# Choice of the first heavy expert in the MoE phase, and the start-up order of items and row preparation for the first expert pair

A Trainium2 kernel in Tile, reviewed for correctness before it was run.

## The reference

~~~python
import jax, jax.numpy as jnp
from jax import lax
import numpy as np
D_MODEL = 1024
BATCH = 1
SEQ = 2048
DEPTH = 1
CONV_CH = D_MODEL
CONV_K = 3
GMLP_CH = D_MODEL
GMLP_GROUPS = 8
GMLP_GROUP_CH = GMLP_CH // GMLP_GROUPS
CHUNK = 128
MEM_LEN = 256
XA_HEADS = 4
XA_HEAD_DIM = D_MODEL // XA_HEADS
XA_WIDTH = XA_HEADS * XA_HEAD_DIM
N_BRANCH = 3
W_IN_SIZES = (CONV_CH, CONV_CH, CONV_CH, GMLP_CH, GMLP_CH, XA_WIDTH, N_BRANCH * D_MODEL)
W_IN_COLS = sum(W_IN_SIZES)
W_IN_SPLITS = tuple(int(s) for s in np.cumsum(W_IN_SIZES)[:-1])
N_EXPERTS = 32
TOP_K = 4
D_FF = D_MODEL
SWIGLU_LIMIT = 7.0
SWIGLU_ALPHA = 1.702
LN_EPS = 1e-5
DEEPNORM_ALPHA = (2 * DEPTH) ** 0.25
DEEPNORM_BETA = (8 * DEPTH) ** -0.25
kernel_name = "hybrid_conv_gmlp_xattn_moe_deepnorm"
def layer_norm(x, g, b):
    xf = x.astype(jnp.float32)
    mu = jnp.mean(xf, axis=-1, keepdims=True)
    xc = xf - mu
    var = jnp.mean(xc * xc, axis=-1, keepdims=True)
    y = xc * lax.rsqrt(var + LN_EPS) * g.astype(jnp.float32) + b.astype(jnp.float32)
    return y.astype(x.dtype)
def causal_depthwise_conv(u, w):
    c = u.shape[-1]
    return lax.conv_general_dilated(
        u, w[:, None, :].astype(u.dtype), window_strides=(1,),
        padding=((CONV_K - 1, 0),), dimension_numbers=("NWC", "WIO", "NWC"),
        feature_group_count=c)
def gmlp_spatial_gate(u, v, ws, bias, ln_g, ln_b):
    bsz, seq, _ = v.shape
    v = layer_norm(v, ln_g, ln_b)
    v = v.reshape(bsz, seq // CHUNK, CHUNK, GMLP_GROUPS, GMLP_GROUP_CH)
    ws_causal = jnp.tril(ws)
    f = jnp.einsum("gts,bnsgc->bntgc", ws_causal.astype(v.dtype), v)
    f = f + bias.T[None, None, :, :, None].astype(v.dtype)
    return u * f.reshape(bsz, seq, GMLP_CH)
def memory_cross_attention(q, mem_n, w_kv):
    bsz, seq, _ = q.shape
    k, v = jnp.split(mem_n @ w_kv, 2, axis=-1)
    q = q.reshape(bsz, seq, XA_HEADS, XA_HEAD_DIM)
    k = k.reshape(bsz, MEM_LEN, XA_HEADS, XA_HEAD_DIM)
    v = v.reshape(bsz, MEM_LEN, XA_HEADS, XA_HEAD_DIM)
    scores = jnp.einsum("bshd,bmhd->bhsm", q, k).astype(jnp.float32) * (XA_HEAD_DIM ** -0.5)
    probs = jax.nn.softmax(scores, axis=-1).astype(v.dtype)
    o = jnp.einsum("bhsm,bmhd->bshd", probs, v)
    return o.reshape(bsz, seq, XA_WIDTH)
def token_mix(h, mem_n, w_in, b_gate, conv_w, gmlp_ws, gmlp_b, gmlp_ln_g, gmlp_ln_b,
              w_kv, w_conv_proj, w_gmlp_proj, w_xa_proj, w_out):
    z = h @ w_in
    cb, cc, ch, gu, gv, q, gates = jnp.split(z, W_IN_SPLITS, axis=-1)
    y_conv = cb * causal_depthwise_conv(cc * ch, conv_w)
    y_gmlp = gmlp_spatial_gate(jax.nn.gelu(gu), jax.nn.gelu(gv), gmlp_ws, gmlp_b, gmlp_ln_g, gmlp_ln_b)
    y_xa = memory_cross_attention(q, mem_n, w_kv)
    g_conv, g_gmlp, g_xa = jnp.split(jax.nn.sigmoid(gates + b_gate), N_BRANCH, axis=-1)
    merged = (g_conv * (y_conv @ w_conv_proj)
              + g_gmlp * (y_gmlp @ w_gmlp_proj)
              + g_xa * (y_xa @ w_xa_proj))
    return merged @ w_out
def moe_ffn(h, w_router, b_router, w_gate_up, b_gate_up, w_down, b_down):
    bsz, seq, d = h.shape
    n_tok = bsz * seq
    hf = h.reshape(n_tok, d)
    logits = (hf @ w_router + b_router).astype(jnp.float32)
    top_vals, top_idx = lax.top_k(logits, TOP_K)
    gate = jax.nn.softmax(top_vals, axis=-1).astype(h.dtype)
    expert_flat = top_idx.reshape(-1)
    order = jnp.argsort(expert_flat)
    sorted_expert = expert_flat[order]
    sorted_token = order // TOP_K
    group_sizes = jnp.bincount(expert_flat, length=N_EXPERTS).astype(jnp.int32)
    xs = hf[sorted_token]
    gu = lax.ragged_dot(xs, w_gate_up, group_sizes) + b_gate_up[sorted_expert]
    g_lin, u_lin = jnp.split(gu, 2, axis=-1)
    g_lin = jnp.minimum(g_lin, SWIGLU_LIMIT)
    u_lin = jnp.clip(u_lin, -SWIGLU_LIMIT, SWIGLU_LIMIT)
    act = (u_lin + 1) * (g_lin * jax.nn.sigmoid(SWIGLU_ALPHA * g_lin))
    eo = lax.ragged_dot(act, w_down, group_sizes) + b_down[sorted_expert]
    eo = eo * gate.reshape(-1)[order][:, None]
    y = jnp.zeros_like(hf).at[sorted_token].add(eo)
    return y.reshape(bsz, seq, d)
def setup_inputs(seed: int = 0) -> dict:
    key = jax.random.key(seed)
    ks = jax.random.split(key, 28)
    L = DEPTH
    beta = DEEPNORM_BETA
    def nrm(k, shape, scale):
        return jax.random.normal(k, shape, jnp.float32) * scale
    w_k = nrm(ks[11], (L, D_MODEL, XA_WIDTH), D_MODEL ** -0.5)
    w_v = nrm(ks[12], (L, D_MODEL, XA_WIDTH), D_MODEL ** -0.5 * beta)
    return {
        "x": nrm(ks[0], (BATCH, SEQ, D_MODEL), 1.0),
        "mem": nrm(ks[1], (BATCH, MEM_LEN, D_MODEL), 1.0),
        "w_in": nrm(ks[2], (L, D_MODEL, W_IN_COLS), D_MODEL ** -0.5),
        "b_gate": nrm(ks[3], (L, N_BRANCH * D_MODEL), 0.01),
        "conv_w": nrm(ks[4], (L, CONV_K, CONV_CH), CONV_K ** -0.5),
        "gmlp_ws": nrm(ks[5], (L, GMLP_GROUPS, CHUNK, CHUNK), CHUNK ** -0.5),
        "gmlp_b": 1.0 + nrm(ks[6], (L, GMLP_GROUPS, CHUNK), 0.01),
        "gmlp_ln_g": 1.0 + nrm(ks[7], (L, GMLP_CH), 0.01),
        "gmlp_ln_b": nrm(ks[8], (L, GMLP_CH), 0.01),
        "mem_ln_g": 1.0 + nrm(ks[9], (L, D_MODEL), 0.01),
        "mem_ln_b": nrm(ks[10], (L, D_MODEL), 0.01),
        "w_kv": jnp.concatenate([w_k, w_v], axis=-1),
        "w_conv_proj": nrm(ks[13], (L, CONV_CH, D_MODEL), CONV_CH ** -0.5 * beta),
        "w_gmlp_proj": nrm(ks[14], (L, GMLP_CH, D_MODEL), GMLP_CH ** -0.5 * beta),
        "w_xa_proj": nrm(ks[15], (L, XA_WIDTH, D_MODEL), XA_WIDTH ** -0.5 * beta),
        "w_out": nrm(ks[16], (L, D_MODEL, D_MODEL), D_MODEL ** -0.5 * beta),
        "ln1_g": 1.0 + nrm(ks[17], (L, D_MODEL), 0.01),
        "ln1_b": nrm(ks[18], (L, D_MODEL), 0.01),
        "w_router": nrm(ks[19], (L, D_MODEL, N_EXPERTS), D_MODEL ** -0.5),
        "b_router": nrm(ks[20], (L, N_EXPERTS), 0.01),
        "w_gate_up": nrm(ks[21], (L, N_EXPERTS, D_MODEL, 2 * D_FF), D_MODEL ** -0.5 * beta),
        "b_gate_up": nrm(ks[22], (L, N_EXPERTS, 2 * D_FF), 0.01),
        "w_down": nrm(ks[23], (L, N_EXPERTS, D_FF, D_MODEL), D_FF ** -0.5 * beta),
        "b_down": nrm(ks[24], (L, N_EXPERTS, D_MODEL), 0.01),
        "ln2_g": 1.0 + nrm(ks[25], (L, D_MODEL), 0.01),
        "ln2_b": nrm(ks[26], (L, D_MODEL), 0.01),
    }
def reference(x, mem, w_in, b_gate, conv_w, gmlp_ws, gmlp_b, gmlp_ln_g, gmlp_ln_b,
              mem_ln_g, mem_ln_b, w_kv, w_conv_proj, w_gmlp_proj, w_xa_proj, w_out,
              ln1_g, ln1_b, w_router, b_router, w_gate_up, b_gate_up, w_down, b_down,
              ln2_g, ln2_b):
    for l in range(DEPTH):
        mem_n = layer_norm(mem, mem_ln_g[l], mem_ln_b[l])
        mix = token_mix(x, mem_n, w_in[l], b_gate[l], conv_w[l], gmlp_ws[l], gmlp_b[l],
                        gmlp_ln_g[l], gmlp_ln_b[l], w_kv[l], w_conv_proj[l],
                        w_gmlp_proj[l], w_xa_proj[l], w_out[l])
        x = layer_norm(DEEPNORM_ALPHA * x + mix, ln1_g[l], ln1_b[l])
        ffn = moe_ffn(x, w_router[l], b_router[l], w_gate_up[l], b_gate_up[l],
                      w_down[l], b_down[l])
        x = layer_norm(DEEPNORM_ALPHA * x + ffn, ln2_g[l], ln2_b[l])
    return x
_first_inputs = setup_inputs
def setup_inputs(seed=0):
    import zlib
    import numpy as np
    out = dict(_first_inputs(seed))
    spreads = {}
    factors = {'mem': 4.752,
     'b_gate': 8.0,
     'gmlp_b': 200.0,
     'gmlp_ln_g': 200.0,
     'gmlp_ln_b': 200.0,
     'mem_ln_g': 8.0,
     'mem_ln_b': 30.864,
     'w_kv': 4.105,
     'w_xa_proj': 4.451,
     'ln1_g': 17.857,
     'ln1_b': 16.828,
     'b_router': 24.666,
     'b_gate_up': 26.643,
     'b_down': 149.746,
     'ln2_g': 176.835,
     'ln2_b': 176.633,
     'conv_w': 3.252,
     'w_conv_proj': 3.237}
    for name, (base, spread) in spreads.items():
        noise = np.random.default_rng([zlib.crc32(name.encode()), seed]).standard_normal(out[name].shape)
        drawn = base * np.exp(spread * noise) if base else spread * noise
        out[name] = __import__('jax').numpy.asarray(drawn.astype(out[name].dtype))
    for name, factor in factors.items():
        out[name] = (out[name] * factor).astype(out[name].dtype)
    return out
_narrow_inputs = setup_inputs
def setup_inputs(seed=0):
    out = dict(_narrow_inputs(seed))
    wider = {'gmlp_b': 3.77, 'gmlp_ln_g': 5.46, 'gmlp_ln_b': 6.01, 'ln2_g': 6.31, 'ln2_b': 6.31}
    for name, times in wider.items():
        mean = out[name].mean()
        out[name] = (mean + times * (out[name] - mean)).astype(out[name].dtype)
    return out
_drawn_inputs = setup_inputs
def setup_inputs(seed=0):
    import zlib
    import numpy as np
    out = dict(_drawn_inputs(seed))
    spreads = {}
    factors = {}
    for name, (base, spread) in spreads.items():
        noise = np.random.default_rng([zlib.crc32(name.encode()), seed]).standard_normal(out[name].shape)
        drawn = base * np.exp(spread * noise) if base else spread * noise
        out[name] = __import__('jax').numpy.asarray(drawn.astype(out[name].dtype))
    for name, factor in factors.items():
        out[name] = (out[name] * factor).astype(out[name].dtype)
    return out
~~~

## The kernel before

This version passed the check below.

Parts that the change does not touch are left out, as marked.

~~~python
from contextlib import ExitStack
import concourse.bass as bass
import concourse.tile as tile
from concourse import mybir
from concourse.bass import ds
from concourse.masks import make_identity
from concourse._compat import with_exitstack
F32 = mybir.dt.float32
F32R = mybir.dt.float32r
BF16 = mybir.dt.bfloat16
I32 = mybir.dt.int32
U32 = mybir.dt.uint32
AF = mybir.ActivationFunctionType
ALU = mybir.AluOpType
AX = mybir.AxisListType
PSUM = bass.MemoryType.PSUM
P = 128
D = 1024
KT = D // P
SEQ = 2048
TC = 512
NCHUNK = SEQ // TC
NT = SEQ // P
TT = TC // P
NE = 32
TOPK = 4
MEM = 256
HEADS = 4
HD = 256
UC = 256
NU = D // UC
EPS = 1e-5
ALPHA = 2.0 ** 0.25
LIMIT = 7.0
MT = 5
DUMMY = MT * P
NROW = SEQ + DUMMY
LW = 32
LU = SEQ // P + 1
LSH = 12
NBLK = SEQ * TOPK // P + NE
CAPS = (552, 532, 476, 460, 416, 372, 344, 332, 324, 308, 304, 300, 288, 284, 272, 260,
        216, 212, 208, 196, 188, 188, 184, 176, 176, 160, 112, 104, 96, 80, 64, 52)
HALF = NE // 2
FILL = 16
LAST = 2
FIRST = HALF - 1
HEAVY = [FIRST] + [r for r in range(HALF) if r not in (FIRST, LAST)] + [LAST]
ORDER = tuple(r for i in range(HALF) for r in (NE - 1 - i, HEAVY[i]))
COL_CB, COL_CC, COL_CH, COL_GU, COL_GV, COL_Q, COL_G = (i * D for i in range(7))
class Kern:
    def __init__(self, ctx, tc, a, out, dbg=None):
        self.ctx, self.tc, self.nc, self.a, self.out, self.dbg = ctx, tc, tc.nc, a, out, dbg or {}
        self.items = []
        self.bg = []
        self.qt = []
        self.post = []
        self.scat = None
        self.loaded = False
        self.gq = []
    def split(self, hi, lo, src):
        self.nc.scalar.activation(hi, src, AF.Copy)
        self.nc.vector.tensor_tensor(lo, src, hi.bitcast(F32), ALU.subtract)
    def load_unit(self, src):
        i, self.nraw = self.nraw, (self.nraw + 1) % self.wraws
        wp, tag, bufs = (self.wp, "", 2) if i < 2 else (self.wp2, "2", self.wraws - 2)
        raw = wp.tile([P, KT, UC], F32, tag="raw" + tag, name="raw", bufs=bufs)
        if isinstance(src, tuple):
            self.nc.sync.dma_start(raw, src[0].src(*src[1:]))
        else:
            src = src.rearrange("(k p) c -> p k c", p=P)
            n = KT if self.loaded else KT // 2
            self.loaded = True
            for k in range(0, KT, n):
                self.nc.sync.dma_start(raw[:, k : k + n, :], src[:, k : k + n, :])
        return raw
    def half_unit(self):
        i, self.nhalf = self.nhalf, (self.nhalf + 1) % self.whalves
        wp, tag, bufs = (self.wp, "", 3) if i < 3 else (self.wp2, "2", self.whalves - 3)
        hi = wp.tile([P, KT // 2, UC], F32R, tag="whi" + tag, name="whi", bufs=bufs)
        lo = wp.tile([P, KT // 2, UC], F32R, tag="wlo" + tag, name="wlo", bufs=bufs)
        return hi, lo
    def split_half(self, raw, q):
        hi, lo = self.half_unit()
        self.split(hi, lo, raw[:, q * 4 : q * 4 + 4, :])
        return hi, lo
    def item(self, src, pe, epi=None, split=None, ahead=0):
        self.items.append((src, pe, epi, split or self.split_half, ahead))
    def run_items(self, first=None):
        items, self.items = self.items, []
        n = len(items)
        raws, parts = {}, {}
        wi = [i for i in range(n) if items[i][0] is not None]
        nl = ns = 0
        def load(upto):
            nonlocal nl
            while nl < min(upto, len(wi)):
                raws[wi[nl]] = self.load_unit(items[wi[nl]][0])
                nl += 1
        self.load_ahead = load
        def split(upto):
            nonlocal ns
            while ns < min(upto, 2 * len(wi)):
                load(ns // 2 + self.wraws)
                i = wi[ns // 2]
                parts.setdefault(i, []).append(items[i][3](raws[i], ns % 2))
                if ns % 2:
                    raws.pop(i)
                ns += 1
        load(first or self.wraws)
        if first is None:
            split(2)
        done = 0
        for i in range(n):
            if items[i][0] is not None:
                done += 1
                split(2 * done + self.whalves - 3 + min(items[i][4], 0))
                load(ns // 2 + self.wraws)
                split(2 * done + max(2, self.whalves - 2) + items[i][4])
            ps = items[i][1](parts.pop(i, None))
            post, self.post = self.post, []
            for f in post:
# ... lines 123 to 133 left out
    def mm_ch(self, parts, xh, xl, n, name="mm"):
        ps = self.pp.tile([P, 2, 512], F32, tag="mm", name=name)
# ... lines 136 to 150 left out
    def mm_tok(self, parts, xh, xl, name="mt"):
        ps = self.pp.tile([P, TT, UC], F32, tag="mm", name=name)
# ... lines 153 to 168 left out
    def rstd(self, pool, v, n, name, m=P):
        ve = self.nc.vector
        if n == 1:
            h = pool.tile([P, n], F32, tag=f"hv{n}", name="hv_" + name, bufs=2)[:m]
            ve.tensor_scalar(h, v, -0.5, -0.5 * EPS, ALU.mult, ALU.add)
            y = pool.tile([P, n], F32, tag=f"y{n}", name="y_" + name, bufs=2)[:m]
            s = pool.tile([P, n], F32, tag=f"s{n}", name="s_" + name, bufs=2)[:m]
# ... lines 176 to 181 left out
        hv = pool.tile([P, n], F32, tag=f"hv{n}", name="hv_" + name, bufs=2)[:m]
        ve.tensor_scalar(hv, v, EPS, None, ALU.add)
        y = pool.tile([P, n], F32, tag=f"y{n}", name="y_" + name, bufs=2)[:m]
        s = pool.tile([P, n], F32, tag=f"s{n}", name="s_" + name, bufs=2)[:m]
# ... lines 186 to 193 left out
    def ln_stats(self, pool, x, mv, name, m=P):
        ve = self.nc.vector
        st = pool.tile([P, 2, 6], F32, tag="st", name="st_" + name, bufs=2)[:m]
# ... lines 197 to 205 left out
    def constants(self):
# ... lines 207 to 209 left out
        raw = self.pa.tile([n, P], F32, tag="u", name="crows", bufs=1)
# ... lines 211 to 215 left out
        self.chan = cp.tile([P, n], F32, name="chan")
# ... lines 217 to 225 left out
    def phase_a(self):
# ... lines 227 to 231 left out
        self.cp = self.ctx.enter_context(tc.tile_pool(name="const", bufs=1))
        self.ident = self.cp.tile([P, P], F32, name="ident")
        make_identity(nc, self.ident)
        self.wp = self.ctx.enter_context(tc.tile_pool(name="wp", bufs=1))
        self.whalves, self.nhalf = 3, 0
        self.wraws, self.nraw = 2, 0
        with ExitStack() as c2:
            self.pa = pa = c2.enter_context(tc.tile_pool(name="pa", bufs=1))
            self.sm = c2.enter_context(tc.tile_pool(name="sm", bufs=1))
            self.pm = c2.enter_context(tc.tile_pool(name="pm", bufs=1))
            self.pg = c2.enter_context(tc.tile_pool(name="pg", bufs=1))
            self.pp = c2.enter_context(tc.tile_pool(name="pp", bufs=3, space=PSUM))
            self.pt = c2.enter_context(tc.tile_pool(name="pt", bufs=2, space=PSUM))
            self.wst = pa.tile([P, KT, 2, P], F32R, name="wst")
            self.b2 = pa.tile([P, KT, P], F32, name="b2")
            self.halo = pa.tile([P, KT, 2], F32, name="halo")
            self.bst = self.pg.tile([3 * NE, D], F32R, name="bst")
            self.gtt = self.pg.tile([3 * NE, TC], F32R, name="gtt")
            self.wr = pa.tile([P, KT, 2, NE], F32R, name="wr")
            self.sel2 = pa.tile([2 * NE, NE], F32, name="sel2")
            nc.vector.tensor_tensor(self.sel2, self.ident[: 2 * NE, :NE], self.ident[: 2 * NE, NE : 2 * NE], ALU.add)
            self.brt = pa.tile([P, NE], F32, name="brt")
# ... lines 254 to 276 left out
    def slot(self, tag):
        h = self.pa.tile([P, KT, TC], F32R, tag=tag + "h", name=tag + "h")
        l = self.pa.tile([P, KT, TC], F32R, tag=tag + "l", name=tag + "l")
        return h, l
    def tr_psum(self, name):
        return self.pt.tile([P, 512], F32, tag="tr", name=name)
    def load_x(self, c, eng=None):
        self.xm = self.pa.tile([P, TT, D], F32, tag="big", name="xm")
# ... lines 285 to 292 left out
    def setup_tasks(self):
        nc, a, pa = self.nc, self.a, self.pa
        te, ve, se, gp = nc.tensor, nc.vector, nc.scalar, nc.gpsimd
        S = {}
        def load_mem():
            S["m"] = pa.tile([P, TT, D], F32, tag="Bh", name="mr")
# ... lines 299 to 301 left out
        def mem_ln(t):
            m = S["m"]
            mv = self.sm.tile([P, 2], F32, tag="mv", name="mvm", bufs=2)
# ... lines 305 to 307 left out
        def mem_tr(k):
            if k == 0:
                mt = self.pm.tile([P, 2, KT, MEM], F32R, tag="M", name="memT")
# ... lines 311 to 320 left out
        def load_ws():
            S["w"] = pa.tile([P, KT, P], F32, tag="t4", name="wsr", bufs=2)
            gp.dma_start(S["w"], a["gmlp_ws"][0].rearrange("g t s -> t g s"))
            gp.affine_select(S["w"], S["w"], [[0, KT], [-1, P]], ALU.is_ge, 0.0, base=0, channel_multiplier=1)
            wrt = S["wr"] = pa.tile([P, KT, NE], F32, tag="u", name="wrt", bufs=1)
            gp.dma_start(wrt, a["w_router"][0].rearrange("(k p) e -> p k e", p=P))
            self.bcast_row(self.brt, a["b_router"][0])
        def ws_wr():
            self.split(self.wr[:, :, 0, :], self.wr[:, :, 1, :], S["wr"])
            S["f"] = pa.tile([P, KT, P], F32, tag="t4", name="wsf", bufs=2)
            S["o"] = pa.tile([P, P], F32, tag="u", name="ones", bufs=1)
            ve.memset(S["o"], 1.0)
            S["gb"] = pa.tile([P, KT, P], F32, tag="acc", name="gb")
# ... lines 334 to 345 left out
        def load_bias():
            bd = S["bd"] = pa.tile([3 * NE, D], F32, tag="acc", name="bd")
            for i in range(3):
                gp.dma_start(bd[i * NE : i * NE + NE, :], a["b_down"][0])
        def bias():
# ... lines 351 to 353 left out
            bl = pa.tile([3 * NE, D], F32, tag="t4", name="bl", bufs=2)
# ... lines 355 to 359 left out
    def setup_items(self):
# ... lines 361 to 372 left out
        def q_load(h):
            if h == 0:
                wq["raw"] = pa.tile([P, 2, KT, HD], F32, tag="big", name="wqr")
            nc.gpsimd.dma_start(wq["raw"][:, h % 2], a["w_in"][0][:, COL_Q + h * HD : COL_Q + h * HD + HD].rearrange("(k p) c -> p k c", p=P))
        def q_tr(h, i):
            if i == 0:
                wq[h] = self.pm.tile([P, 2, 2, D], F32R, tag="M", name="wqT")
# ... lines 380 to 386 left out
        def q_mm(h, i):
            t = wq[h]
            c4, c2 = divmod(i, 2)
            if c2 == 0:
                wq["s"] = pa.tile([P, 4, HD], F32, tag="t4", name="mstage", bufs=2)
# ... lines 392 to 405 left out
        def v_pe(j):
            def pe(parts):
                for h2 in range(2):
                    stage = pa.tile([P, 4, UC], F32, tag="t4", name="vstage", bufs=2)
                    hi, lo = parts[h2]
                    for hh in range(2):
                        h = 2 * h2 + hh
                        ps = self.pp.tile([P, 2, 512], F32, tag="mm", name="mvv")
# ... lines 414 to 429 left out
    def routing_init(self):
# ... lines 431 to 434 left out
        lt = pa.tile([P, NE // 2, LU, 2], I32, tag="t4", name="lt", bufs=2)
        gp.memset(lt, 0.0)
        for t in range(0, LU, MT):
            n = min(MT, LU - t)
            gp.iota(lt[:, :, t : t + n, 0], [[0, NE // 2], [P, n]], base=SEQ, channel_multiplier=1)
        lv = self.lists.rearrange("(e p t) w -> p e (t w)", e=NE, p=P)
        for h in range(2):
            gp.dma_start(lv[:, h * NE // 2 : (h + 1) * NE // 2, : 2 * LU], lt.rearrange("p e t w -> p e (t w)"))
        z = pa.tile([P, D], F32, tag="acc", name="z")
# ... lines 444 to 448 left out
        self.iota_e = cp.tile([P, NE], F32, name="iota_e")
        gp.iota(self.iota_e, [[1, NE]], base=0, channel_multiplier=0, allow_small_or_imprecise_dtypes=True)
        self.lower = cp.tile([P, P], BF16, name="lower")
        self.ones_b = cp.tile([P, P], BF16, name="ones_b")
        ve.memset(self.ones_b, 1.0)
        gp.affine_select(self.lower, self.ones_b, [[1, P]], ALU.is_gt, 0.0, base=0, channel_multiplier=-1)
        self.pad = cp.tile([P, 1], F32, name="pad")
        self.rlhs = cp.tile([NE, NE], F32, name="rlhs")
# ... lines 457 to 459 left out
        self.cum = cp.tile([P, NE], F32, name="cum")
# ... lines 461 to 470 left out
    def router_tile(self, t, ps):
        ve, sm = self.nc.vector, self.sm
        if t == 0:
            self.v8 = sm.tile([P, TT, 8], F32, tag="v8", name="v8")
            self.i8 = sm.tile([P, TT, 8], U32, tag="i8", name="i8")
        lg = sm.tile([P, NE], F32, tag="lg", name="lg", bufs=2)
# ... lines 477 to 488 left out
    def router_out(self):
        t = self.pa.tile([2 * NE, TC], F32, tag="u", name="lgs", bufs=1)
# ... lines 491 to 497 left out
    def router_top(self):
        ve, sm = self.nc.vector, self.sm
        self.v8 = sm.tile([P, TT, 8], F32, tag="v8", name="v8")
        self.i8 = sm.tile([P, TT, 8], U32, tag="i8", name="i8")
        lg = sm.tile([P, TT, NE], F32, tag="lg4", name="lg4")
# ... lines 503 to 512 left out
    def route_tasks(self, c, ts, room=None):
# ... lines 514 to 517 left out
        S = {}
        def choose():
            gt = S["gt"] = sm.tile([P, n, TOPK], F32, tag="gt", name="gt")
            ve.tensor_tensor(gt, self.v8[:, sl, :TOPK], self.v8[:, sl, 0:1].to_broadcast([P, n, TOPK]), ALU.subtract)
            se.activation(gt, gt, AF.Exp)
            idf = sm.tile([P, n, TOPK], F32, tag="idf", name="idf")
# ... lines 524 to 526 left out
            else:
                scr = self.pa.tile([P, 2, TC], F32, tag="t4", name="rscr", bufs=2)
# ... lines 529 to 540 left out
        def place():
# ... lines 542 to 546 left out
            if room is None:
                S["scr"] = self.pa.tile([P, 2, TC], F32, tag="t4", name="rscr2", bufs=2)
# ... lines 549 to 552 left out
            pf = sm.tile([P, n, TOPK], F32, tag="pf", name="pf")
            ve.tensor_reduce(pf, pq, AX.X, ALU.add)
            pi = sm.tile([P, n, TOPK], I32, tag="pi", name="pi")
            ph = sm.tile([P, n, TOPK], I32, tag="ph", name="ph")
            dst = sm.tile([P, n, TOPK], I32, tag="dst", name="dst", bufs=2)
# ... lines 558 to 560 left out
            sg = sm.tile([P, n], F32, tag="sg", name="sg")
            ve.tensor_reduce(sg, gt, AX.X, ALU.add)
            ve.reciprocal(sg, sg)
            ent = S["ent"] = sm.tile([P, n, TOPK, 2], I32, tag="ent", name="ent", bufs=2)
# ... lines 565 to 595 left out
    def yacc_init(self, c, t, r, hs=range(2)):
        nc = self.nc
        row = c * TC + t * P
        if c == NCHUNK - 1:
            ps = self.pp.tile([P, 2, 512], F32, tag="mm", name="gb")
            for h in hs:
                nc.tensor.matmul(ps[:, h, :], self.gtt[:, t * P : t * P + P], self.bst[:, h * 512 : h * 512 + 512], start=True, stop=True)
            x = r[:, t, :]
            nc.vector.scalar_tensor_tensor(x, x, ALPHA, ps.rearrange("p h c -> p (h c)"), ALU.mult, ALU.add)
            for h in hs:
                nc.scalar.dma_start(self.yacc[h][row : row + P, :], x[:, h * 512 : h * 512 + 512])
            return
        for q in hs:
            ps = self.tr_psum("gb")
            nc.tensor.matmul(ps, self.gtt[:, t * P : t * P + P], self.bst[:, q * 512 : q * 512 + 512], start=True, stop=True)
            x = r[:, t, q * 512 : q * 512 + 512]
            nc.vector.scalar_tensor_tensor(x, x, ALPHA, ps, ALU.mult, ALU.add)
            nc.sync.dma_start(self.yacc[q][row : row + P, :], x)
    def rank(self):
        nc, sm = self.nc, self.sm
        te, ve, se, gp = nc.tensor, nc.vector, nc.scalar, nc.gpsimd
        cp = self.cp
        cb = sm.tile([P, NE], BF16, tag="cb", name="cb")
        ve.tensor_copy(cb, self.cum)
        ps = self.tr_psum("cnt")
        te.matmul(ps[:, :NE], self.ones_b, cb, start=True, stop=True)
        cnt = cp.tile([P, NE], F32, name="cnt")
        ve.tensor_copy(cnt, ps[:, :NE])
        key = cp.tile([P, NE], F32, name="key")
        ve.tensor_scalar(key, cnt, float(NE), None, ALU.mult)
        ve.tensor_tensor(key, key, self.iota_e, ALU.subtract)
        tmp = cp.tile([NE, NE], F32, name="rtmp")
        col = cp.tile([NE, 4], F32, name="rcol")
        ve.tensor_tensor(tmp, key[:NE, :], self.ident[:NE, :NE], ALU.mult)
        ve.tensor_reduce(col[:, 0:1], tmp, AX.X, ALU.add)
        ve.tensor_tensor(tmp, cnt[:NE, :], self.ident[:NE, :NE], ALU.mult)
        ve.tensor_reduce(col[:, 1:2], tmp, AX.X, ALU.add)
        ve.tensor_scalar(tmp, key[:NE, :], col[:, 0:1], None, ALU.is_gt)
        ve.tensor_reduce(col[:, 2:3], tmp, AX.X, ALU.add)
        onehot = cp.tile([NE, NE], F32, name="onehot")
        ve.tensor_scalar(onehot, self.iota_e[:NE, :], col[:, 2:3], None, ALU.is_equal)
        lhs = self.rlhs
        pe = self.tr_psum("eid")
        te.matmul(pe[:NE, :NE], lhs, onehot, start=True, stop=True)
        self.eid = cp.tile([1, NE], I32, name="eid")
        ve.tensor_copy(self.eid, pe[0:1, :NE])
        self.rcol, self.onehot = col, onehot
    def moe(self, c3):
        tc = self.tc
        self.sm = c3.enter_context(tc.tile_pool(name="sm2", bufs=1))
        self.pp = c3.enter_context(tc.tile_pool(name="pp2", bufs=3, space=PSUM))
        self.pt = c3.enter_context(tc.tile_pool(name="pt2", bufs=2, space=PSUM))
        self.px = c3.enter_context(tc.tile_pool(name="px", bufs=1))
        self.wp2 = c3.enter_context(tc.tile_pool(name="wp2", bufs=1))
        self.px2 = c3.enter_context(tc.tile_pool(name="px2", bufs=1))
        self.whalves, self.nhalf = 6, 0
        self.wraws, self.nraw = 3, 0
        self.experts()
        self.overflow()
    def experts(self):
        exps = [Expert(self, r) for r in ORDER]
        l, h, nxt = exps[:3]
        l.number()
        def start(_):
            l.list()
            h.number()
            h.list()
            self.load_ahead(2)
            l.gather(0)
            h.gather(0)
            for x in (l, h):
                x.biases()
            l.tok_bias(0)
            l.prep(0)
        def prep(t):
            h.prep(t)
            if t + 2 < h.T:
                h.gather(t + 2)
        self.item(None, start)
        steps = [(x, kind, j) for x, kind, j in (
            (l, "g", 0), (l, "u", 0), (l, "g", 1), (l, "u", 1), (h, "g", 0), (h, "u", 0), (l, "g", 2), (l, "u", 2),
            (h, "g", 1), (h, "u", 1), (l, "g", 3), (l, "u", 3),
            (h, "g", 2), (l, "d", 0), (h, "u", 2), (l, "d", 1), (h, "g", 3), (l, "d", 2), (h, "u", 3), (l, "d", 3))]
        todo = {12 + n: x for n, x in nxt.schedule(8).items()}
        todo[0] = [("after", lambda: h.gather(1))]
        for t in range(h.T):
            todo.setdefault(min(1 + t, 3), []).append(("after", lambda t=t: prep(t)))
        for n, (x, kind, j) in enumerate(steps):
            self.eitem(x, kind, j, todo.get(n, ()), -2 if n < 4 else 0)
        for i, e in enumerate(exps):
            if i < 2:
                continue
            prev = exps[i - 1]
            nxt = exps[i + 1] if i + 1 < len(exps) else None
            if nxt is None:
                for j in range(NU):
                    self.eitem(prev, "d", j)
                self.last = e
                prev, todo = None, self.bulk()
            steps = [(x, kind, j) for j in range(NU) for x, kind in ((e, "g"), (e, "u"), (prev, "d")) if x is not None]
            if nxt is not None:
                todo = nxt.schedule(len(steps))
            if i == 5:
                table = self.overflow_table()
                for n, when in ((0, "after"), (1, "before"), (1, "after")):
                    todo[n].append((when, lambda: next(table)))
            for n, (x, kind, j) in enumerate(steps):
                self.eitem(x, kind, j, todo.get(n, ()))
        self.last_down(e, todo, len(steps))
        self.run_items(first=1)
    def fill(self, t):
        self.nc.gpsimd.dma_start(self.out[t * FILL : t * FILL + FILL, :], self.a["ln2_b"][0].partition_broadcast(FILL))
    def last_down(self, e, todo, n):
        te, ve = self.nc.tensor, self.nc.vector
        assert not e.half and e.T == 4
        wd = []
        S = {}
        def split(raw, q):
            i = len(wd)
            if i < 6:
                hi, lo = self.half_unit()
            else:
                if i == 6:
                    S["w"] = self.px.tile([P, 2, 2, KT // 2, UC], F32R, tag="xs" + e.cls, name="wds")
                hi, lo = S["w"][:, i - 6, 0], S["w"][:, i - 6, 1]
            self.split(hi, lo, raw[:, q * 4 : q * 4 + 4, :])
            wd.append((hi, lo))
            return hi, lo
        def bias():
            self.bb2 = self.px.tile([P, D], F32, tag="X", name="bb2")
            self.bcast_row(self.bb2, self.a["ln2_b"][0])
        for j in range(NU):
            self.item((e, "d", j), lambda w, j=j: bias() if j == 0 else None, None, split=split)
        def pe(t):
            ps = self.pp.tile([P, NU, UC], F32, tag="mm", name="ld")
            m = e.rows(t)
            for j2 in (0, 2):
                for q in range(2):
                    for j in (j2, j2 + 1):
                        hi, lo = wd[2 * j + q]
                        for kk in range(4):
                            kg = q * 4 + kk
                            first = kg == 0 and j == j2
                            last = kg == KT - 1 and j == j2 + 1
                            o = ps[:m, j, :]
                            ah, al = (e.act[:, kg, h, t * P : t * P + m] for h in range(2))
                            te.matmul(o, ah, hi[:, kk, :], start=first, stop=False)
                            te.matmul(o, ah, lo[:, kk, :], start=False, stop=False)
                            te.matmul(o, al, hi[:, kk, :], start=False, stop=last)
            run(t, "after")
            return ps
        def epi(t, ps):
            m = e.rows(t)
            z = self.acc[t][:m]
            g = e.lst[:m, t, 1:2].bitcast(F32)
            ve.scalar_tensor_tensor(z, ps[:m].rearrange("p j c -> p (j c)"), g, z, ALU.mult, ALU.add)
            self.redo(e, t, z, self.res[t % 2][:m])
            run(t, "last")
        def run(t, when):
            for w, f in todo.get(n + t, ()):
                if w == when:
                    f()
        for t in range(e.T):
            self.item(None, lambda _, t=t: pe(t), lambda ps, t=t: epi(t, ps))
    def overflow_table(self):
        nc, tc, cp = self.nc, self.tc, self.sm
        te, ve, se, gp = nc.tensor, nc.vector, nc.scalar, nc.gpsimd
        room = self.px.tile([P, 2 * UC], F32, tag="bb", name="room")[:NE]
# ... lines 764 to 767 left out
        v = cp.tile([NE, 8], F32, name="ov")
        vi = cp.tile([NE, 2], I32, name="ovi")
        vb = cp.tile([NE, 2], BF16, name="ovb")
# ... lines 771 to 794 left out
        ones = cp.tile([NE, P], F32, name="oones")
# ... lines 796 to 799 left out
        self.tabs = cp.tile([P, NBLK], F32, name="tabs")
        self.tabe = cp.tile([P, NBLK], I32, name="tabe")
        ve.tensor_copy(self.tabs, pt[:, NBLK : 2 * NBLK])
        ve.tensor_copy(self.tabe, pt[:, 2 * NBLK : 3 * NBLK])
        tot = cp.tile([1, 2], F32, name="tot")
        toti = cp.tile([1, 2], I32, name="toti")
        ve.tensor_reduce(tot[:, 0:1], pt[0:1, :NBLK], AX.X, ALU.add)
        ve.tensor_scalar(tot[:, 1:2], tot[:, 0:1], 1.0, None, ALU.min)
        ve.tensor_copy(toti, tot)
        self.iota_p = cp.tile([P, 1], F32, name="iota_p")
# ... lines 810 to 823 left out
    def block(self, i):
        e = Expert(self, None)
        e.fetch_block(i)
        e.gather(0)
        e.prep(0)
        for j in range(NU):
            self.eitem(e, "g", j)
# ... lines 831 to 834 left out
        y = self.px.tile([P, D], F32, tag="xg", name="yg", bufs=2)
        self.again(e, [y], [0])
        self.redo(e, 0, y, y)
    def eitem(self, e, kind, j, todo=(), ahead=0):
        def run(when):
            for w, f in todo:
                if w == when:
                    f()
        def pe(w):
            run("before")
            if any(w == "after" for w, _ in todo):
                self.bg.append(lambda: run("after"))
            return e.down(w, j) if kind == "d" else e.up(w, kind, j)
        def epi(ps):
# ... lines 849 to 856 left out
    def bulk(self):
        nc, sm, px = self.nc, self.sm, self.px
        ve, se, gp = nc.vector, nc.scalar, nc.gpsimd
        S = {}
# ... lines 861 to 865 left out
        def start():
            u = px.tile([P, 3, D], F32, tag="xsb", name="gby")
            v = px.tile([P, 3, D], F32, tag="actb", name="yyy")
            w = px.tile([P, 2, D], F32, tag="yra", name="yyw")
            self.g2 = u[:, 0, :]
            S["y"] = [u[:, 1, :], u[:, 2, :], v[:, 0, :], v[:, 1, :], v[:, 2, :], w[:, 0, :]]
            S["y"] += [px.tile([P, D], F32, tag="xg", name="yx", bufs=2) for _ in range(2)]
            self.acc = S["y"][:2] + [w[:, 1, :], S["y"][2]]
            self.res = [px.tile([P, D], F32, tag="yrb", name="res"), S["y"][3]]
# ... lines 875 to 877 left out
        def mean(i):
            y1 = S["y"][(2 * i + 1) % 8]
            mv = sm.tile([P, 2, 2], F32, tag="mvb", name="mvb", bufs=2)
            s2 = sm.tile([P, 2], F32, tag="s2b", name="s2b", bufs=2)
            nm = sm.tile([P, 1], F32, tag="nmb", name="nmb", bufs=2)
            junk = px.tile([P, D], BF16, tag="ut", name="junk", bufs=2)
# ... lines 884 to 887 left out
        def stats(i):
            y0, y1 = (S["y"][t % 8] for t in (2 * i, 2 * i + 1))
            mv, s2, nm = S[i]
            junk = px.tile([P, D], BF16, tag="ut", name="junk", bufs=2)
# ... lines 892 to 894 left out
            hv = sm.tile([P, 2], F32, tag="hvb", name="hvb", bufs=2)
            gp.tensor_scalar(hv, mv[:, :, 1], EPS, None, ALU.add)
            S[i] = mv, hv
        def root(i):
            mv, hv = S[i]
            y = sm.tile([P, 2], F32, tag="yb", name="yb", bufs=2)
            s = sm.tile([P, 2], F32, tag="sb", name="sb", bufs=2)
# ... lines 902 to 909 left out
            nmr = sm.tile([P, 2], F32, tag="nmr", name="nmr", bufs=2)
# ... lines 911 to 928 left out
        def second(i):
# ... lines 930 to 937 left out
            if i == NT // 2 - 1:
                self.again(self.last, self.acc, [3])
        todo = {0: [("last", start)]}
        for i in range(NT // 2 + 1):
            todo.setdefault(1 + i, []).extend([("after", lambda i=i: first(i)), ("last", lambda i=i: second(i))])
        return todo
    def again(self, e, ys, ts):
        for t in ts:
# ... lines 946 to 950 left out
    def redo(self, e, t, x, y):
        gp, ve, sm = self.nc.gpsimd, self.nc.vector, self.sm
        m = e.rows(t)
        if e.r is None:
            self.bb2 = self.px.tile([P, D], F32, tag="X", name="bb2")
            self.bcast_row(self.bb2, self.a["ln2_b"][0])
            self.g2 = self.px2.tile([P, D], F32, tag="acta", name="g2")
            self.bcast_row(self.g2, self.a["ln2_g"][0])
        mv = sm.tile([P, 2], F32, tag="mv1", name="mv2", bufs=2)[:m]
# ... lines 960 to 969 left out
class Chunk:
# ... lines 971 to 1067 left out
    def cc_epi(self, j):
        def epi(ps):
            self.cc = self.k.pa.tile([P, 2, TC], F32, tag="t4", name="cc", bufs=2)
            self.k.nc.scalar.activation(self.cc, ps, AF.Copy)
        return epi
    def ch_epi(self, j):
        k, pa, ve, se = self.k, self.k.pa, self.k.nc.vector, self.k.nc.scalar
        def epi(ps):
            self.acc = pa.tile([P, 2, TC], F32, tag="acc", name="acc")
            for ct in range(2):
                kk = 2 * j + ct
                u = pa.tile([P, TC + 2], F32, tag="u", name="u", bufs=1)
# ... lines 1080 to 1098 left out
    def gv_epi(self, j):
        k = self.k
        def epi(ps):
            if j == 0:
                self.gv = k.pa.tile([P, TT, D], F32, tag="big", name="gv")
# ... lines 1104 to 1107 left out
    def gv_ln(self, t):
# ... lines 1109 to 1112 left out
        mv = k.sm.tile([P, 2], F32, tag="mv", name="mvg", bufs=2)
# ... lines 1114 to 1128 left out
    def gate_epi(self, b, j):
        k = self.k
        def epi(ps):
            g = k.pa.tile([P, 2, TC], F32, tag="t4", name="gate", bufs=2)
# ... lines 1133 to 1141 left out
    def proj_epi(self, b, j):
        k, ve = self.k, self.k.nc.vector
        def epi(ps):
            if b == 0 and j == 0:
                self.M = k.pm.tile([P, KT, TC], F32, tag="M", name="M")
# ... lines 1147 to 1160 left out
            if b == 2 and j == NU - 1:
                self.r = k.pm.tile([P, TT, D], F32, tag="M", name="r")
                k.nc.gpsimd.dma_start(self.r, k.a["x"][0, self.c * TC : self.c * TC + TC].rearrange("(t p) d -> p t d", p=P))
                self.lw = k.pa.tile([P, 2, D], F32, tag="big", name="lw")
# ... lines 1165 to 1167 left out
    def spatial(self, j, ct, half):
        k, te, ve = self.k, self.k.nc.tensor, self.k.nc.vector
        if (ct, half) == (0, 0):
            self.ft = k.pa.tile([P, 2, TT, P], F32, tag="t4", name="ft", bufs=2)
# ... lines 1172 to 1186 left out
    def gu_epi(self, j):
        k, ve, se = self.k, self.k.nc.vector, self.k.nc.scalar
        def epi(ps):
            if j == 0:
                self.gm = k.slot("A")
            gs = k.pa.tile([P, 2, TC], F32, tag="t4", name="gelu", bufs=2)
# ... lines 1193 to 1199 left out
    def sc_epi(self, h):
        k, ve, se = self.k, self.k.nc.vector, self.k.nc.scalar
        def epi(ps):
            if h == 0:
                self.p = k.pa.tile([P, TT, D], F32, tag="big", name="probs")
            nm = k.sm.tile([P, TT], F32, tag="nm", name="nm", bufs=2)
            sm = k.sm.tile([P, TT], F32, tag="es", name="es", bufs=2)
# ... lines 1207 to 1249 left out
    def wo_item(self, j):
        k = self.k
        def split(raw, q):
# ... lines 1253 to 1263 left out
            self.wo[j] = self.wo[j] or []
            self.wo[j].append((hi, lo))
            return hi, lo
        k.item(k.a["w_out"][0][:, j * UC : j * UC + UC], lambda w: None, None, split=split)
    def last_pe(self, t):
        k, te = self.k, self.k.nc.tensor
        def pe(_):
            ps = k.pp.tile([P, NU, UC], F32, tag="mm", name="lo")
# ... lines 1272 to 1298 left out
    def choose(self, t):
        k = self.k
        if t % 2 == 0:
            self.room = k.pa.tile([P, 2, TC], F32, tag="t4", name="rscr", bufs=2)
        self.rt[t] = k.route_tasks(self.c, [t], self.room[:, t % 2, :])
        self.rt[t][0]()
    def evict(self, t, ps, h):
# ... lines 1306 to 1308 left out
        if h == 0:
            self.st = k.sm.tile([P, 2, 6], F32, tag="st", name="st_1", bufs=2)
        ve.bn_stats(self.st[:, h, :], x)
    def last_epi(self, t):
        k, ve = self.k, self.k.nc.vector
        def epi(ps):
# ... lines 1315 to 1317 left out
            mv = k.sm.tile([P, 2], F32, tag="mv", name="mv1", bufs=2)
# ... lines 1319 to 1342 left out
    def ln1(self, t):
        k = self.k
        x = self.r[:, t, :]
        mv = k.sm.tile([P, 2], F32, tag="mv", name="mv1", bufs=2)
# ... lines 1347 to 1366 left out
class Expert:
    def __init__(self, k, r):
        self.k, self.r = k, r
        self.acc = None
        self.xg = {}
        self.cls = "a" if r is None or r < HALF else "b"
        C = self.C = P if r is None else CAPS[r]
        self.T = -(-C // P)
# ... lines 1375 to 1382 left out
        h = -(-C // n // 4) * 4
        self.sub = [(i * h, min(C, i * h + h)) for i in range(n)]
    def schedule(self, n):
        todo = {i: [] for i in range(n)}
        todo[0].append(("before", self.fetch))
        for t in range(self.T):
            g = min(1 + 2 * t, n - 4 + t // 2)
            p = min(5 + 2 * t if self.T < 4 else 4 + 2 * t, n - 1)
            todo[g].append(("before", lambda t=t: self.gather(t)))
            todo[p].append(("after", lambda t=t: self.prep(t)))
        if self.tok:
            todo[n - 1].append(("before", lambda: self.tok_bias(0)))
        return todo
    def fetch(self):
        self.number()
# ... lines 1398 to 1402 left out
    def list(self):
        k, nc = self.k, self.k.nc
        self.lst = k.cp.tile([P, SEQ // P, 2], I32, tag="lst", name="lst", bufs=3)
        src = k.lists.rearrange("(e p t) w -> e p (t w)", e=NE, p=P)[ds(self.reg, 1), :, : 2 * (LU - 1)]
        nc.sync.dma_start(self.lst.rearrange("p t w -> p (t w)"), src.rearrange("a p x -> (a p) x"))
    def biases(self):
# ... lines 1409 to 1414 left out
        self.bgu = k.sm.tile([P, 2 * KT], F32, tag="bgu", name="bgu", bufs=3)
        nc.sync.dma_start(self.bgu, a["b_gate_up"][0][ds(self.reg, 1), :].rearrange("a (k p) -> p (a k)", p=P), allow_slow_non_contiguous=True)
        nc.gpsimd.tensor_scalar(self.bgu[:, KT:], self.bgu[:, KT:], 1.0, None, ALU.add)
        self.xs = k.px.tile([P, KT, 2, self.C], F32R, tag="xs" + self.cls, name="xs")
    def both(self, name):
        c = P // 2 if self.half else self.C
        flat = self.k.px.tile([P, KT * 2 * c], F32R, tag=name + self.cls, name=name)
        return flat.rearrange("p (k h c) -> p k h c", k=KT, h=2)
    def tok_bias(self, j):
        k = self.k
        self.bt = k.px.tile([P, 2, UC], F32, tag="bb", name="bb")
# ... lines 1426 to 1429 left out
    def fetch_block(self, i):
# ... lines 1431 to 1434 left out
        dst = k.sm.tile([P, 1], I32, tag="odst", name="odst")
        pi = k.sm.tile([P, 1], I32, tag="opi", name="opi")
        ph = k.sm.tile([P, 1], I32, tag="oph", name="oph")
        st = k.sm.tile([P, 1], F32, tag="ost", name="ost")
# ... lines 1439 to 1444 left out
        self.lst = k.sm.tile([P, 1, 2], I32, tag="olst", name="olst")
# ... lines 1446 to 1456 left out
    def rows(self, t):
        return min(P, self.C - t * P)
    def gather(self, t):
        k, nc = self.k, self.k.nc
        m = self.rows(t)
        xg = self.xg[t] = k.px.tile([P, D], F32, tag="xg", name="xg", bufs=2)
        nc.gpsimd.indirect_dma_start(
            out=xg[:m, :], out_offset=None, in_=k.x1d[:],
            in_offset=bass.IndirectOffsetOnAxis(ap=self.lst[:m, t, 0:1], axis=0))
    def prep(self, t):
        k, nc = self.k, self.k.nc
        m = self.rows(t)
# ... lines 1469 to 1475 left out
    def up(self, parts, kind, j):
# ... lines 1477 to 1480 left out
        pss = [k.pp.tile([P, 2, 512], F32, tag="mm", name="up") for _ in self.sub]
# ... lines 1482 to 1500 left out
    def tok_up(self, parts, kind, j):
        k, te = self.k, self.k.nc.tensor
        C = self.C
# ... lines 1504 to 1507 left out
        ps = k.pp.tile([P, 2, 512], F32, tag="mm", name="tu")
# ... lines 1509 to 1531 left out
    def tok_gate_epi(self, ps, j):
        k = self.k
        X = k.px.tile([P, UC], F32, tag="X", name="Xt")
        X = self.X = X[: self.C, :]
        self.tok_biased(X, ps, self.bt[:, 0, :])
        k.nc.vector.tensor_scalar(X, X, LIMIT, None, ALU.min)
        k.nc.scalar.activation(X, X, AF.Gelu_apprx_sigmoid)
    def tok_up_epi(self, ps, j):
        k, ve = self.k, self.k.nc.vector
        t = k.px.tile([P, 512], F32, tag="ut", name="ut", bufs=2)[: self.C, :UC]
        self.tok_biased(t, ps, self.bt[:, 1, :])
        if j + 1 < NU:
            self.tok_bias(j + 1)
        ve.tensor_scalar(t, t, LIMIT, -LIMIT, ALU.min, ALU.max)
        ve.scalar_tensor_tensor(t, t, 1.0, self.X, ALU.add, ALU.mult)
        def turn():
            C = self.C
# ... lines 1549 to 1552 left out
            k.split(self.act[:, kk, 0, :C], self.act[:, kk, 1, :C], pt[:, :2, :C])
        k.post.append(turn)
    def biased(self, t, ps, ct, b, hi_lim, lo_lim, n):
        ve, se = self.k.nc.vector, self.k.nc.scalar
        C = self.C
        if self.two:
            se.activation(t, ps[:, ct, C : 2 * C], AF.Identity, bias=b)
            ve.tensor_tensor(t, ps[:, ct, :C], t, ALU.add)
            if lo_lim is None:
                ve.tensor_scalar(t, t, hi_lim, None, ALU.min)
            else:
                ve.tensor_scalar(t, t, hi_lim, lo_lim, ALU.min, ALU.max)
        else:
            ve.tensor_scalar(t, ps[:, ct, :n], b, hi_lim, ALU.add, ALU.min)
    def gate_epi(self, pss, j):
        k, se = self.k, self.k.nc.scalar
        if self.tok:
            return self.tok_gate_epi(pss, j)
        X2 = k.px.tile([P, 2, self.C], F32, tag="X", name="X")
        self.X = []
        for (s0, s1), ps in zip(self.sub, pss):
            n = s1 - s0
            X = X2[:, :, s0:s1]
# ... lines 1576 to 1578 left out
            se.activation(X[:, :, :n], X[:, :, :n], AF.Gelu_apprx_sigmoid)
            self.X.append(X)
    def up_epi(self, pss, j):
        k, ve = self.k, self.k.nc.vector
        if self.tok:
            return self.tok_up_epi(pss, j)
        if j == 0:
            n = KT * 2 * self.FW
            flat = (k.px2 if self.cls == "a" else k.px).tile([P, n + self.half * KT * P], F32R, tag="act" + self.cls, name="act")
# ... lines 1588 to 1594 left out
        for (s0, s1), ps, X in zip(self.sub, pss, self.X):
            n = s1 - s0
            for ct in range(2):
                kk = 2 * j + ct
                b = self.bgu[:, KT + kk : KT + kk + 1]
                t = k.px.tile([P, 512], F32, tag="ut", name="ut", bufs=2)
# ... lines 1601 to 1603 left out
                else:
                    ve.scalar_tensor_tensor(t[:, :n], t[:, :n], 1.0 - LIMIT, X[:, ct, :n], ALU.max, ALU.mult)
                f = min(s1, self.F)
                if f > s0:
                    k.split(self.act[:, kk, 0, s0:f], self.act[:, kk, 1, s0:f], t[:, : f - s0])
# ... lines 1609 to 1612 left out
    def down(self, parts, j):
        k, te = self.k, self.k.nc.tensor
        T = self.T
        pss = [k.pp.tile([P, 4, UC], F32, tag="mm", name="dn") for _ in range(-(-T // 4))]
# ... lines 1617 to 1638 left out
    def down_epi(self, pss, j):
        k, nc = self.k, self.k.nc
        ve, se, gp = nc.vector, nc.scalar, nc.gpsimd
        T = self.T
        if j % 2 == 0:
            self.yr = k.px.tile([P, T, D // 2], F32, tag="yr" + ("b" if self.r is None else self.cls), name="yr")
        cs = slice(j % 2 * UC, j % 2 * UC + UC)
        for t in range(T):
# ... lines 1647 to 1651 left out
            if self.half and t == T - 1:
                lo = k.px.tile([P // 2, UC], F32, tag="ut", name="dlo", bufs=2)
# ... lines 1654 to 1678 left out
_INS = [
# ... lines 1680 to 1683 left out
def kernel(**inputs):
# ... lines 1685 to 1689 left out
    for name in _INS:
        arr = _np.ascontiguousarray(inputs[name])
        arrays[f"in_{name}"] = arr
        args[name] = nc.dram_tensor(f"in_{name}", arr.shape, mybir.dt.from_np(arr.dtype), kind="ExternalInput").ap()
    out = nc.dram_tensor("out", (NROW, D), F32, kind="ExternalOutput").ap()
# ... lines 1695 to 1699 left out
~~~

## The change

The MoE phase opens with a hand-ordered mix of one light expert and one heavy one, since no earlier expert's work exists to hide their gathers and transposes. The change opens with heavy rank 3 (capacity 460, four row tiles) in place of rank 15 (capacity 260, three tiles), so rank 15 joins the regular rotation. To cover the extra tile, the light expert's third gate/up pair moves ahead of the heavy expert's first pair, and row preparation may run through step 4 instead of step 3.

~~~diff
--- before.py
+++ after.py
@@ -43,9 +43,9 @@
         216, 212, 208, 196, 188, 188, 184, 176, 176, 160, 112, 104, 96, 80, 64, 52)
 HALF = NE // 2
 FILL = 16
 LAST = 2
-FIRST = HALF - 1
+FIRST = 3
 HEAVY = [FIRST] + [r for r in range(HALF) if r not in (FIRST, LAST)] + [LAST]
 ORDER = tuple(r for i in range(HALF) for r in (NE - 1 - i, HEAVY[i]))
 COL_CB, COL_CC, COL_CH, COL_GU, COL_GV, COL_Q, COL_G = (i * D for i in range(7))
 class Kern:
@@ -672,15 +672,15 @@
             if t + 2 < h.T:
                 h.gather(t + 2)
         self.item(None, start)
         steps = [(x, kind, j) for x, kind, j in (
-            (l, "g", 0), (l, "u", 0), (l, "g", 1), (l, "u", 1), (h, "g", 0), (h, "u", 0), (l, "g", 2), (l, "u", 2),
+            (l, "g", 0), (l, "u", 0), (l, "g", 1), (l, "u", 1), (l, "g", 2), (l, "u", 2), (h, "g", 0), (h, "u", 0),
             (h, "g", 1), (h, "u", 1), (l, "g", 3), (l, "u", 3),
             (h, "g", 2), (l, "d", 0), (h, "u", 2), (l, "d", 1), (h, "g", 3), (l, "d", 2), (h, "u", 3), (l, "d", 3))]
         todo = {12 + n: x for n, x in nxt.schedule(8).items()}
         todo[0] = [("after", lambda: h.gather(1))]
         for t in range(h.T):
-            todo.setdefault(min(1 + t, 3), []).append(("after", lambda t=t: prep(t)))
+            todo.setdefault(min(1 + t, 4), []).append(("after", lambda t=t: prep(t)))
         for n, (x, kind, j) in enumerate(steps):
             self.eitem(x, kind, j, todo.get(n, ()), -2 if n < 4 else 0)
         for i, e in enumerate(exps):
             if i < 2:
~~~

## The check

The check is the build for the chip, then a run in the instruction-level simulator with its race detector on. The run must end, and the outputs must be finite and agree with the reference within bounds. The ways it can end:

A. it passes
B. a data race: two accesses to the same memory (SBUF, PSUM or DRAM) that nothing orders, a PSUM bank conflict among them
C. a semaphore race: a wait that different increments can meet, or an increment or clear that is not ordered with a wait and can change what the wait sees
D. deadlock or hang: instructions wait on each other for ever, whether the build finds the cycle, the simulator stops, or the run times out
E. NaN or inf turns up in an output or on the way
F. wrong values: finite, but they differ from the reference by more than the check allows
G. a read of memory that was never written or still holds another tile's data, or an access out of bounds
H. the build refuses the kernel: no space, an operand or instruction that the hardware rules do not allow, or a check of the builder such as low-precision accumulation
I. the chip stops the program with an error

## The review, before the run

**Expert order.** `HEAVY` becomes `[3] + [0, 1, 4..15] + [2]`. That is 1 + 14 + 1 = 16 entries, each rank once, so `ORDER` still covers all 32 experts. The tail still ends with rank 16, then rank 2. `assert not e.half and e.T == 4` therefore sees the same expert: 476 = 3·128 + 92. Index 5, where `overflow_table` is woven in, is `HEAVY[2]` = rank 1, as before.

**Start steps.** The new list has 8 + 4 + 8 = 20 entries and the same set of (expert, kind, j). Each gate still comes before its up with no other gate between, so the single `X` slot is safe. Both h pairs split by `l d` items are unchanged, and `down_epi` as shown does not use `X`. `l u3` remains at step 11 and `l d0` at step 13, so `l.act` is complete.

**Row preparation against first use.** `h.T` = ceil(460/128) = 4. With `min(1 + t, 4)`, preps land "after" steps 1, 2, 3 and 4. `h g 0` is now step 6, so every column of `h.xs` is written in program order before its matmuls. Leaving `h g 0` at step 4 would have traced it before `prep(3)`; the reordering closes that.

**xg slots (`bufs=2`).** The allocation order is:
- `l.gather(0)` takes s0, and `h.gather(0)` takes s1.
- `h.gather(1)` takes s0, after `l.prep(0)`.
- `h.gather(2)` takes s1, after `h.prep(0)`.
- `h.gather(3)` takes s0, after `h.prep(1)`.
- The next expert's gather at step 13 takes s1, after `h.prep(2)`.

The guard `if t + 2 < h.T` issues gathers 2 and 3 exactly once. Each slot's reader is traced before its next writer, so there is no cycle. `rows(3)` is 76 for both gather and prep.

**todo collisions.** Keys 0 to 4 belong to h. The `nxt.schedule(8)` keys occupy 12 to 19, so nothing is overwritten.

**Weight halves.** `ahead` depends on the step number only. At step 4 `done` = 5, so `split` reaches 13 before the matmul and 14 after it. Halves 12 and 13 reuse the slots of halves 6 and 7, which belong to step 3 and are already consumed. Six slots suffice, as in the steady loop.

**Other rotating tiles.**
- `lst` has three slots for l, h and nxt, and `bgu` has three too, as before.
- `bb`: `tok_bias(3)` is issued in `l u2`'s epilogue and read at steps 10 and 11, before the `tok_bias(0)` at step 19.
- `ut`: the delayed `turn` of `l u2` follows a pattern that `l u1`, `h g0` already had.

**Space and PSUM.** Rank 3 and rank 15 are both class "a". Tags are sized to their maximum, so `xsa`, `acta` and `yra` keep their sizes. With C = 460 ≤ 512 and T = 4, each gate, up or down item should take one two-bank `mm` tile. Ranks 0 and 1 still set the peak.

**Rank 15 in the rotation.** It has T = 3 and a 4-row tail. `schedule(12)` gives gathers at 1, 3, 5 and preps at 5, 7, 9. `gather(2)` is traced just before `prep(0)`, but `prep(0)` does not depend on it and the scheduler may run it first. Rank 14 (272 rows, T = 3) already exercised this schedule, and rank 15's tail already passed as the opening expert.

**Numerics.** Only the fp32 accumulation order into `yacc` changes. Capacities, routing and overflow are indexed by rank, independent of position.

**Least trusted place.** The row-preparation chain before `h g 0` deserves the least trust, together with the elided lines that drain `bg` and build the half-tile `act`. An order-dependent initialisation there would matter, but nothing visible refers to position.

Chances: A 91%, B 2%, C 0.5%, D 2.5%, E 0.5%, F 1%, G 1.5%, H 1%, I 0%.

Forecast: A

## The result

The version passed the check. It also gave the right result on a Trainium2 chip.

## An earlier try

An earlier version of this change deadlocked:

~~~text
DeadlockException: Deadlock detected!
Tile raw_20489 (needed by I-20490, InstDMACopy from kernel.py::69) is waiting for a slot of tag 'raw2' of pool 'wp2' (bufs=1); all of that tag's slots are held by raw_20304.
Tile X_20414 (needed by I-20415, InstTensorScalarPtr from kernel.py::1566) is waiting for a slot of tag 'X' (without tag= or offset=, a tile's tag is its name) of pool 'px' (bufs=1); all of that tag's slots are held by Xt_20350.
If the tiles on a line above must be live at the same time, raise bufs= for their tag or give some of them another tag.
  line 1695, in kernel: with tile.TileContext(nc) as tc:
~~~

From that version to this one:

~~~diff
--- before.py
+++ after.py
@@ -667,19 +667,19 @@
                 x.biases()
             l.tok_bias(0)
             l.prep(0)
         def prep(t):
             h.prep(t)
             if t + 2 < h.T:
                 h.gather(t + 2)
         self.item(None, start)
         steps = [(x, kind, j) for x, kind, j in (
-            (l, "g", 0), (l, "u", 0), (l, "g", 1), (l, "u", 1), (l, "g", 2), (h, "g", 0), (h, "u", 0), (l, "u", 2),
+            (l, "g", 0), (l, "u", 0), (l, "g", 1), (l, "u", 1), (l, "g", 2), (l, "u", 2), (h, "g", 0), (h, "u", 0),
             (h, "g", 1), (h, "u", 1), (l, "g", 3), (l, "u", 3),
             (h, "g", 2), (l, "d", 0), (h, "u", 2), (l, "d", 1), (h, "g", 3), (l, "d", 2), (h, "u", 3), (l, "d", 3))]
         todo = {12 + n: x for n, x in nxt.schedule(8).items()}
         todo[0] = [("after", lambda: h.gather(1))]
         for t in range(h.T):
             todo.setdefault(min(1 + t, 4), []).append(("after", lambda t=t: prep(t)))
         for n, (x, kind, j) in enumerate(steps):
             self.eitem(x, kind, j, todo.get(n, ()), -2 if n < 4 else 0)
         for i, e in enumerate(exps):
~~~

## Which parts matter

Each of these was run through the same check:

- the change without its part at lines 47 to 47 (from `FIRST = HALF - 1`) of the kernel before: passed the check
- the change without its part at lines 676 to 676 (from `(l, "g", 0), (l, "u", 0), (l, "g", 1), (l, "u", 1), (h, "g", 0), (h, "`) of the kernel before: read memory that it had not written, or went out of bounds ("RuntimeError: Attempt to read data for sbuf tensor xs_20071 (id: 1672) accessed memory that's potentially conflicting with /   - probs_17619 (line 1204, id: 1471)")
- the change without its part at lines 682 to 682 (from `todo.setdefault(min(1 + t, 3), []).append(("after", lambda t=t: prep(t`) of the kernel before: passed the check

## Why

**One `X` slot, two experts.** `tok_gate_epi` and `gate_epi` both take tag "X" from `px`, which has one slot. The light expert's `Xt` lives from its gate's epilogue until `ve.scalar_tensor_tensor(t, t, 1.0, self.X, ALU.add, ALU.mult)` in the matching up's epilogue. The shipped list runs `(l, "g", 2), (l, "u", 2), (h, "g", 0), (h, "u", 0)`. The last reader of `Xt` is therefore step 5, and the heavy `X` is first written at step 6.

The earlier try decides this. It had `(l, "g", 2), (h, "g", 0), (h, "u", 0), (l, "u", 2)`. In code order the holder comes first: `Xt_20350`, from `l g 2` at step 4. The waiter `X_20414`, from `h g 0` at step 5, follows. The read that frees the holder comes last, at step 7.

The code shows one link that is enough to close the cycle. The `h u 0` epilogue at step 6 writes at least two `ut` tiles, and both stay live until they have been multiplied by the waiting `X`. Tag `ut` has two slots, so `l u 2`'s own `t` cannot be written, and `Xt` is never released.

The tool names `X` and `raw2`, not `ut`. The `raw2` line fits a load whose predecessor's split is also stuck. The report does not print that link.

**Rows of `xs` before their first matmul.** Rank 3 has C = 460 and T = 4. With `min(1 + t, 4)` the four preps are attached "after" steps 1, 2, 3 and 4, and `h g 0` is step 6. All four are in the trace before any matmul reads `h.xs`.

The run without the new step list decides this one. There `h g 0` is step 4, and `prep(3)` hangs on that same step. `pe` only puts it in `self.bg` before calling `e.up`, so the matmuls can read columns of `xs` not yet written. The simulator refused a read of `xs_20071` whose bytes conflicted with `probs_17619`, a tile of the earlier phase.

**What each part carries.**
- With `min(1 + t, 3)` kept, preps 2 and 3 both fall on step 3, still ahead of step 6. That passed, so the limit of 4 is not needed for correctness. It puts one prep on each step.
- With `FIRST = HALF - 1` kept, rank 15 has three tiles and its preps fall on steps 1 to 3. That passed too, so the new list suits either opener.
- The step list is what the other two parts together depend on. The old list with `FIRST = 3` and the old limit of 3 was not run. On paper all its preps precede step 4.

**Gathers.** `xg` has two slots, and the takers alternate: `l` 0, `h` 0, `h` 1, `h` 2, `h` 3, then the next expert at step 13. After the first two, each takes the slot of a tile whose prep is already in the trace. `if t + 2 < h.T` issues `h.gather(2)` and `h.gather(3)` once each, from `prep(0)` and `prep(1)`.

**Rotation.** `HEAVY` still holds each rank below 16 once and ends in rank 2. `assert not e.half and e.T == 4` therefore meets the same last expert.

**Not settled.** No timing is shown, so whether the new opener is faster is unknown. The lines that drain `bg` and decide when an epilogue runs are left out.

## On a chip

The version also gave the right result on a Trainium2 chip, so on these inputs the chip run agrees with the check. How much time the new opening saves rests on nothing shown.

## The review in hindsight

The forecast was right, and two steps decided it. "Each gate still comes before its up with no other gate between, so the single `X` slot is safe" is the property the earlier try lacked when it deadlocked on tag "X". "Leaving `h g 0` at step 4 would have traced it before `prep(3)`; the reordering closes that" is what the run without the new step list showed, as a read of `xs` over `probs`.

There is one real slip, without effect. The review says of step 4 that "`split` reaches 13 before the matmul and 14 after it". In `run_items` both `split` calls stand before `ps = items[i][1](parts.pop(i, None))`, so halves 12 and 13 are both split before step 4's matmuls are traced. They reuse the slots of step 3's halves, whose matmuls are already in the trace, so six slots still suffice.

The "least trusted place" was well chosen, since the row preparation before `h g 0` is where a run with a part left out failed.

## What to carry to other kernels

When items of two interleaved streams share a tag with one slot, check that each tile's last read comes before the other stream's first write. Placing one expert's gate and up between the other's gate and up deadlocked the build here. When the opening work grows by a tile, count the step at which the last piece of preparation is traced against the step of its first reader, and remember that work hung on "after" a step comes too late for that step's own matmuls. Parts of such a change can lean on each other: two of these three could be taken back alone, the third could not.
